# A change to a kernel

A Trainium2 kernel in raw Bass. Each change is traced through the code before it is run; then its result is given, and at the end why.

## The inputs

From the reference program:

~~~python
D_MODEL = 1024
BATCH = 1
SEQ = 256
DEPTH = 2
GRID_W = 64
CTX_LEN = 256
HEAD_DIM = 64
N_HEADS_TOTAL = D_MODEL // HEAD_DIM
A_HEADS = N_HEADS_TOTAL // 2
A_KV_HEADS = A_HEADS // 4
A_REP = A_HEADS // A_KV_HEADS
B_HEADS = N_HEADS_TOTAL // 4
C_HEADS = N_HEADS_TOTAL // 4
DIFF_DIM = HEAD_DIM // 2
WIN_H_MAX = 8
WIN_W = 16
Q_BLOCK = 128
FFN_DIM = ((8 * D_MODEL // 3 + 127) // 128) * 128
ROPE_THETA = 10000.0
EPS = 1e-6
IN_SIZES = (A_HEADS * HEAD_DIM, A_KV_HEADS * HEAD_DIM, A_KV_HEADS * HEAD_DIM,
            B_HEADS * HEAD_DIM, B_HEADS * HEAD_DIM, B_HEADS * HEAD_DIM,
            C_HEADS * HEAD_DIM, C_HEADS * HEAD_DIM, C_HEADS * HEAD_DIM)
IN_COLS = A_HEADS * HEAD_DIM + 2 * A_KV_HEADS * HEAD_DIM + 3 * B_HEADS * HEAD_DIM + 3 * C_HEADS * HEAD_DIM
N_META = 16
BLOCK = 128
N_PAD = BLOCK - N_META
FOX_HEADS = 8
FOX_HEAD_DIM = D_MODEL // 16
FOX_WIDTH = FOX_HEADS * FOX_HEAD_DIM
GLA_HEADS = 4
GLA_WIDTH = D_MODEL // 2
GLA_DK = GLA_DV // 2
def setup_inputs(seed=0):
    out = dict(first_inputs(seed))
    for name, value in second_inputs(seed + 1).items():
        if name != "x":
            out[name + "_2"] = value
    return out
def setup_inputs(seed=0):
    import zlib
    import numpy as np
    out = dict(_drawn_inputs(seed))
    spreads = {}
    factors = {'g_norm1': 8.0,
     'gq_a': 8.0,
     'gk_a': 8.0,
     'gq_b': 8.0,
     'gk_b': 8.0,
     'rpb_b': 8.0,
     'gq_c': 8.0,
     'gk_c': 8.0,
     'lambda_q1': 6.446,
     'lambda_k1': 5.477,
     'lambda_q2': 5.983,
     'lambda_k2': 3.208,
     'g_subln': 22.815,
     'g_norm2': 5.505,
     'conv_b': 5.971,
     'g_gla_out_2': 95.966,
     'g_post_ffn1_2': 24.032,
     'g_pre_ffn2_2': 22.549,
     'g_post_ffn2_2': 45.577,
     'w_alpha_up_2': 4.149,
     'b_alpha_2': 8.0,
     'b_f_2': 64.0,
     'g_pre_ffn1_2': 8.0,
     'g_pre_mix_2': 8.0,
     'g_post_mix_2': 26.657}
    for name, (base, spread) in spreads.items():
        noise = np.random.default_rng([zlib.crc32(name.encode()), seed]).standard_normal(out[name].shape)
        drawn = base * np.exp(spread * noise) if base else spread * noise
        out[name] = __import__('jax').numpy.asarray(drawn.astype(out[name].dtype))
    for name, factor in factors.items():
        out[name] = (out[name] * factor).astype(out[name].dtype)
    return out
~~~

## The kernel

This version passes the check below. Parts that the changes do not touch are left out, as marked.

~~~python
import math
from contextlib import ExitStack
import numpy as np
import concourse.bass as bass
from concourse import mybir
F32 = mybir.dt.float32
F32R = mybir.dt.float32r
I32 = mybir.dt.int32
ALU = mybir.AluOpType
ACT = mybir.ActivationFunctionType
AX = mybir.AxisListType
P = 128
D = 1024
KT = D // P
FT = 22
TX = 256
TC = 256
T1 = TX + TC
NMETA = 16
T2 = NMETA + TX
# ... lines 21 to 23 left out
CH = KT * P
ADA_RING = 8
AHEAD = 3
GROUP = 3
# ... lines 28 to 49 left out
    at, n = {("c", 0): 0, ("c_ctx", 0): 8}, 16
# ... lines 51 to 62 left out
class Step:
    def __init__(self, i, k, unroll):
        self.i, self.k, self.unroll, self.j = i, k, unroll, i * unroll + k
    def over(self, base, d):
        return self.i * (self.unroll // d) + (base + self.k) // d
def steps(eng, n, unroll, peel=0, tail=0):
    turns = n // unroll
    if turns - peel < 2:
        peel = turns
# ... lines 72 to 85 left out
        self.name, self.source, self.n, self.tiles, self.n0, self.g0 = name, source, n, tiles, n0, g0
def plan():
# ... lines 88 to 97 left out
    stages, n0, g0 = {}, 0, 0
    for name, source, n, tiles in spec:
        stages[name] = Stage(name, source, n, tiles, n0, g0)
        n0 += n
        g0 += tiles
# ... lines 103 to 110 left out
def build_program(nc, io):
# ... lines 112 to 114 left out
    with ctx:
        top = [0]
        def sb(name, shape, dtype=F32, at=None):
            size = 4 * int(np.prod(shape[1:]))
            size = -(-size // 32) * 32
            if at is None:
                at = top[0]
                top[0] += size
            return nc.alloc_sbuf_tensor_at(name, [P] + list(shape[1:]), dtype, offset=base + at)
        slab_bytes = 212832
        slab = ctx.enter_context(nc.sbuf_tensor("slab", [P, slab_bytes // 4], F32))
        base = nc.sbuf_base - slab_bytes if nc.sbuf_base >= slab_bytes else 0
        xT = sb("xT", [P, KT, T1])
# ... lines 128 to 133 stand in the diff
        ident = sb("ident", [P, P])
        ones = sb("ones", [P, P])
        cols = sb("cols", [P, n_rows])
        eps_col = sb("eps_col", [P, 1])
# ... lines 138 to 140 left out
        lam = sb("lam", [P, 2, 8])
        ada_sel = sb("ada_sel", [P, 2])
        silu_c = sb("silu_c", [P, KT, 2])
        hmax = sb("hmax", [P, 2, 2])
        hsum = sb("hsum", [P, 4, 2])
        hinv = sb("hinv", [P, 4, 2])
# ... lines 147 to 152 stand in the diff
        first_top = top[0]
        top[0] = ffn_top
        nsq0 = sb("nsq0", [P, KT, T2])
        nrstd0 = sb("nrstd0", [P, 3, T2])
        assert top[0] <= first_top
        top[0] = arena
# ... lines 159 to 163 left out
        top[0] = arena
        c_turn = sb("c_turn", [P, 2, 4, P])
        top[0] = arena + 4 * T1 * (FT - 2)
        products_a = sb("products_a", [P, 2, 512])
        top[0] = arena + 4 * T1 * (2 * FT - 4)
        weights_a = sb("weights_a", [P, 2, CH])
        assert top[0] == ffn_top
        weights_b = nc.alloc_sbuf_tensor_at("weights_b", [P, 2, CH], F32, offset=base + h_at)
        products_b = nc.alloc_sbuf_tensor_at("products_b", [P, 2, 512], F32, offset=base + h_at + 8 * CH)
        top[0] = arena
        rows_in = sb("rows_in", [P, n_rows // P, P])
        top[0] = arena
        qkL = nc.alloc_sbuf_tensor_at("qkL", [P, 13, T1], F32R, offset=base + top[0])
# ... lines 177 to 212 left out
        silu2 = sb("silu2", [P, 2, T2])
        act32b = sb("act32b", [P, 2, T2])
# ... lines 215 to 263 left out
        ps = ctx.enter_context(nc.psum_tensor("ps", [P, 8, BANK], F32))
        def sem(name):
            return ctx.enter_context(nc.semaphore(name))
# ... lines 267 to 269 left out
        weights_loaded = [sem(f"weights_loaded{slot}") for slot in range(2)]
# ... lines 271 to 281 left out
        bank_free = [sem(f"bank_free{b}") for b in range(4)]
# ... lines 283 to 296 left out
        lam_prod = sem("lam_prod")
        lam_sum = sem("lam_sum")
        lam_exp = sem("lam_exp")
        mod_ready = sem("mod_ready")
        sq_ready = sem("sq_ready")
# ... lines 302 to 307 stand in the diff
        last_pair = sem("last_pair")
        t_ready = sem("t_ready")
        hh_ready = sem("hh_ready")
        h_ready = sem("h_ready")
        x_ready = sem("x_ready")
# ... lines 313 to 333 left out
        pair_l = sem("pair_l")
# ... lines 335 to 412 left out
        before = None
# ... lines 414 to 422 left out
        order = sorted(norms.values(), key=lambda n: n.idx)
        split_before, post_before = {}, {}
# ... lines 425 to 465 left out
        PAIRS = (6, 7, 0, 1, 2, 3, 4, 5)
# ... lines 467 to 491 left out
        def head_tiles(l):
            tq = T1 if l == 0 else TX
# ... lines 494 to 514 left out
        S = stages
        pair0 = {"up0": 0, "up1": FT, "up1_0": 2 * FT, "up2_0": 3 * FT, "up1_1": 4 * FT, "up2_1": 5 * FT}
# ... lines 517 to 526 left out
        def _(sp):
# ... lines 528 to 536 left out
            for st in stages.values():
                w = io[st.source[0]][st.source[1]]
                first = st.source[2] if len(st.source) > 2 else 0
                down = st.name.startswith("down")
                for s in steps(sp, st.n, 12 if down else RING):
                    if st.n0 == 0 and s.j < EARLY:
                        continue
                    slot = (st.n0 + s.k) % RING
                    sp.wait_ge(l_split, st.n0 + s.j + 1)
                    if down:
                        part = s.k % 3
                        size = DOWN_PARTS[part] * P
                        src = w[bass.ds(s.over(0, 3), 1), :, part * CH:part * CH + size].rearrange("o p c -> (o p) c")
                    else:
                        size = CH
                        src = w[bass.ds(s.j + first, 1)].rearrange("o p c -> (o p) c")
                    sp.dma_start(raw[:, slot, 0:size], src).then_inc(raw_loaded[slot], 16)
# ... lines 554 to 559 left out
        def _(pool):
            pool.dma_start(ident[:], io["ident"]).then_inc(tables_loaded, 16)
            for half in range(2):
                ks = slice(KT // 2 * half, KT // 2 * (half + 1))
                for dst, name in ((xT[:, ks, X0:T1], "xT"), (xT[:, ks, 0:TC], "ctxT")):
                    pool.dma_start(dst, io[name].rearrange("(k p) t -> p k t", p=P)[:, ks]).then_inc(x_loaded[half], 16)
            for l in range(2):
                def swap_keys():
                    pool.wait_ge(qk_low, N_HEADT * l + 1)
                    for dst, src in ((swapH, qkH), (swapL, qkL)):
                        pool.dma_start(dst[0:64, :], src[64:128, 8, :]).then_inc(swap_ready, 16)
                        pool.dma_start(dst[64:128, :], src[0:64, 8, :]).then_inc(swap_ready, 16)
# ... lines 572 to 580 left out
                else:
                    pool.wait_ge(h_ready, 8 * (2 * l + 1))
# ... lines 583 to 603 left out
                if l == 0:
# ... lines 605 to 607 left out
                    for j in range(2, NADA):
                        weights = weights_a if j < SUM_EARLY else weights_b
                        if j == SUM_EARLY:
                            up = stages["up0"]
                            pool.wait_ge(chunk_used, RING + up.n0 + up.n)
                        pool.wait_ge(c_summed, 2 * (j - 1))
                        pool.dma_start(weights[:, j % 2, :], io["w_ada"][1, j]).then_inc(weights_loaded[j % 2], 16)
            pool.wait_ge(h_ready, 24)
            pool.dma_start(xT[:, :, X2:X0], io["metaT"].rearrange("(k p) t -> p k t", p=P)).then_inc(meta_loaded, 16)
            for l in range(2):
                pool.wait_ge(y_ready, y_tiles[f"down1_{l}"] + 8)
                for dst, name in ((mask[:, T2 - P:T2], "causal"), (lmask[:], "lmask"), (wal[32:48], "wal%d" % l)):
                    src = io["w_alpha"][l].rearrange("r (t c) -> r t c", c=P) if name.startswith("wal") else io[name]
                    pool.dma_start(dst, src).then_inc(mix_tables, 16)
# ... lines 622 to 628 left out
                pool.memset(mask[:, 0:T2 - P], 0.0).then_inc(pool_set, 1)
        @block.tensor
        def _(pe):
            def product(out, a_h, a_l, b_h, b_l, start, stop):
# ... lines 633 to 641 stand in the diff
                    pe.wait_ge(bank_free[bank], (st.g0 + c) // 4 + 1)
                for k in ks:
# ... lines 644 to 657 stand in the diff
                    slot, bank = (st.n0 + s.k) % RING, (st.g0 + s.k) % 4
                    pe.wait_ge(l_split, RING + st.n0 + s.j + 1)
                    pe.wait_ge(bank_free[bank], s.over(st.g0, 4) + 1)
                    first = latest if latest and isinstance(s.j, int) and s.j == 0 else {}
                    order = [k for k in range(KT) if k not in first] + sorted(first)
# ... lines 663 to 670 stand in the diff
                    if after:
                        after(s)
            def token_major(st, tiles, hook):
                for i, (j, w) in enumerate(groups(st)):
                    slot, banks = (st.n0 + j) % RING, [(st.g0 + j + i) % 4 for i in range(w)]
                    pe.wait_ge(l_split, RING + st.n0 + j + w)
                    for b, bank in enumerate(banks):
                        pe.wait_ge(bank_free[bank], (st.g0 + j + b) // 4 + 1)
                    for t, t0 in enumerate(tiles):
                        out = ps[:, banks[t // 2 if w == 2 else 0], (t % (4 // w)) * w * P:(t % (4 // w) + 1) * w * P]
                        for k in range(KT):
                            b_h, b_l = wh[:, slot:slot + w, k * P:(k + 1) * P], wl[:, slot:slot + w, k * P:(k + 1) * P]
                            last = product(out, hH[:, k, t0:t0 + P], hL[:, k, t0:t0 + P], b_h, b_l, k == 0, k == KT - 1)
# ... lines 684 to 697 left out
            def widen(s):
# ... lines 699 to 704 left out
                    last.then_inc(c_turned, 1)
            def fold_sums():
                pe.wait_ge(fold_ready, 1)
                pe.wait_ge(c_summed, 2 * NADA)
# ... lines 709 to 715 stand in the diff
                    if part == 0:
                        pe.wait_ge(bank_free[bank], s.i + (st.g0 + s.k // 3) // 4 + 1)
                    for k in range(DOWN_PARTS[part]):
# ... lines 719 to 726 stand in the diff
                pe.matmul(ps[:, 5, 0:n.T], ones[:], n.nrstd[:, 0, 0:n.T], start=True, stop=False)
                pe.wait_ge(sq_ready, 8 * n.idx + 8)
                pe.matmul(ps[:, 5, 0:n.T], ones[:], n.nsq[:, 1, 0:n.T], start=False, stop=True).then_inc(ss_ready, 1)
            def late_norm(n):
# ... lines 731 to 734 left out
            def pair_attention(l):
                def scores(st):
# ... lines 737 to 744 left out
                    if st.bias:
                        for c in range(2):
                            last = pe.matmul(ps[:, b + c, 0:TX], ident[:], st.bias[c], start=False, stop=True,
# ... lines 748 to 758 left out
                def values(st):
# ... lines 760 to 765 left out
                    if st.first and st.idx >= 4:
                        pe.wait_ge(pair_l, 6 * l + st.idx - 3)
# ... lines 768 to 775 left out
                n, tq = len(run), T1 if l == 0 else TX
# ... lines 777 to 808 left out
            for l in range(2):
                tq = T1 if l == 0 else TX
# ... lines 811 to 813 left out
                else:
                    pe.wait_ge(silu_c_ready, 1)
                    for j in range(ADA_FIRST):
                        g, slot = j // 4, j % ADA_RING
                        if j % 4 == 0 and g >= 2:
                            pe.wait_ge(ada_row_ready, g - 1)
                        pe.wait_ge(ada_loaded[slot], 16 * (j // ADA_RING + 1))
# ... lines 821 to 852 left out
                def rotated(i):
# ... lines 854 to 858 left out
                    pe.matmul(ps[:, rot_bank(l, i), 0:TX], blocks[:, 2, :], qk[:, tiles[i][0], 0:TX], start=True, stop=True).then_inc(rot_ready, 1)
# ... lines 860 to 875 left out
                for i in range(GROUP, N_HEADT):
                    st, s, bank, (_, _, _, _, T) = head_chunk(l, i)
                    slot = (st.n0 + s.j) % RING
                    pe.wait_ge(l_split, RING + st.n0 + s.j + 1)
                    pe.wait_ge(bank_free[bank], (st.g0 + s.j) // 4 + 1)
                    for k in range(KT):
                        last = product(ps[:, bank, 0:T], *tile_w(slot, k), hH[:, k, 0:T], hL[:, k, 0:T], k == 0, k == KT - 1)
# ... lines 883 to 896 left out
                    pe.wait_ge(*after_tile(S[f"v{l}"], t))
                pe.wait_ge(qk_low, N_HEADT * (l + 1))
                pe.wait_ge(swap_ready, 64 * (l + 1))
                pe.wait_ge(bias_ready, l + 1)
# ... lines 901 to 912 stand in the diff
                st, n = S[f"mix_{l}"], norms["pre_mix", l]
                def dense(ci):
                    kind, di = ORDER[ci]
                    slot = (st.n0 + ci) % RING
                    pe.wait_ge(l_split, RING + st.n0 + ci + 1)
                    if kind != "dense":
                        out_tiles(kind, di, slot)
                        return
                    bank = di if di < 4 else di % 2
                    if di < 4:
                        pe.wait_ge(bank_free[bank], (st.g0 + di) // 4 + 1)
# ... lines 924 to 926 left out
                    for k in range(KT):
                        last = product(ps[:, bank, lo:T2], *tile_w(slot, k), hH[:, k, lo:T2], hL[:, k, lo:T2], k == 0, k == KT - 1)
                        if ci == GROUP and k == 5:
                            late_norm(n)
                    last.then_inc(chunk_used, 1)
                def out_tiles(kind, j, slot):
                    high, low = (foxHL[:, 0:4], foxHL[:, 4:8]) if kind == "fox" else (glaH[:], glaL[:])
# ... lines 934 to 991 left out
                def pairwise(lhs, rhs):
                    for h in range(4):
                        p0, t = (h % 2) * 64, h // 2
# ... lines 995 to 999 left out
                def meta_pairs(lhs, rhs, at):
                    for h in range(4):
                        p0, t = (h % 2) * 64, h // 2
# ... lines 1003 to 1006 left out
                def cross():
                    pe.wait_ge(xlev_ready, 8 * l + 1)
                    pe.wait_ge(lev_read, 8 * l + 1)
                    for h in range(4):
                        p0, t = (h % 2) * 64, h // 2
# ... lines 1012 to 1080 left out
                        if lev < 4 and l == 0:
                            meta_pairs(x, x, lev)
                        pairwise(x, x)
            for l in range(2):
# ... lines 1085 to 1092 stand in the diff
                mix(l)
                lo = late_lo(l)
                pe.wait_ge(mix_evicted, MIX_DENSE * (l + 1))
                pe.wait_ge(out_evicted, 16 * l + 14)
                feature_major(S[f"out_{l}"], T2, (actH2, actL2), peel=1, lo=lo,
                              latest={k: ((merge_h, 8 * l + k + 1), (merge_l, 8 * l + k + 1)) for k in range(KT)})
# ... lines 1099 to 1101 left out
        def _(act):
            links = [0]
            def link(ins):
                links[0] += 1
                ins.then_inc(act_chain, 1)
                act.wait_ge(act_chain, links[0])
            def split(st, s, ahead=AHEAD):
                base = st.n0 + ahead
                if isinstance(s.j, int) and base + s.j >= n_chunks:
                    return
                slot = (base + s.k) % RING
                act.wait_ge(raw_loaded[slot], s.over(base, RING) * 16 + 16)
                act.wait_ge(chunk_used, base + s.j + 1)
                act.activation(wh[:, slot, :], raw[:, slot, :], ACT.Copy).then_inc(h_split, 1)
# ... lines 1116 to 1121 left out
            def modulated(n):
                base = 8 * split_before[n.idx]
                for k in range(KT):
                    act.wait_ge(t_ready, base + k + 1)
# ... lines 1126 to 1128 left out
                    ins.then_inc(hh_ready, 1)
            def root(n):
                act.wait_ge(ss_ready, n.idx + 1)
                act.activation(n.rstd, ps[:, 5, n.lo:n.T], ACT.Ln, bias=eps_col[:]).then_inc(ln_ready, 1)
                act.wait_ge(ln_ready, n.idx + 1)
                act.activation(n.rstd, n.rstd, ACT.Exp, scale=-0.5).then_inc(root_ready, 1)
            def gained(n, k):
                act.activation(hH[:, k, n.lo:T2], xs(k, n.lo), ACT.Copy, scale=col(n.which, n.layer, k)).then_inc(hh_ready, 1)
# ... lines 1137 to 1154 left out
            def pair_attention(l):
                tq = T1 if l == 0 else TX
# ... lines 1157 to 1163 left out
                def round_pair(st):
                    act.wait_ge(pair_pv, st.g + 1)
                    act.activation(hH[:, st.p, 0:tq], ps[:, st.bank, 0:tq], ACT.Copy).then_inc(pair_h, 1)
                def squares(st):
# ... lines 1168 to 1171 left out
                    act.activation(csq, ps[:, st.bank, 0:tq], ACT.Square).then_inc(diff_sq, 1)
# ... lines 1173 to 1175 left out
                for i in range(n + 7):
                    if 3 <= i < n + 3:
                        copy_even(run[i - 3])
                    if 7 <= i < n + 7 and run[i - 7].last and run[i - 7].diff:
                        st = run[i - 7]
                        act.wait_ge(diff_ms, 2 * l + st.idx + 1)
                        act.activation(crs, ps[:, st.bank, 0:tq], ACT.Ln, bias=eps_col[:]).then_inc(diff_ln, 1)
# ... lines 1183 to 1193 left out
                    if 8 <= i and i - 8 < n and run[i - 8].last and run[i - 8].diff:
                        st = run[i - 8]
                        act.wait_ge(diff_n, 2 * l + st.idx + 1)
                        act.activation(hH[:, st.p, 0:tq], csum[:, 0:tq], ACT.Copy).then_inc(diff_h, 1)
            def silus(st, p0, lo):
                def round_act(s, back, j):
                    act.wait_ge(act32_ready, p0 + j + 1)
                    act.activation(actH2[:, bass.ds(j, 1), lo:].rearrange("p a t -> p (a t)"), act32b[:, back % 2, lo:],
                                   ACT.Copy).then_inc(actH_ready, 1)
                for s in steps(act, st.n, RING, peel=1):
                    bank = (st.g0 + s.k) % 4
                    if not presplit(st, s, st):
# ... lines 1206 to 1212 stand in the diff
                round_act(None, FT - 1, FT - 1)
            def values_to_sbuf(st, dst, tiles, after):
                for which, (j, w) in enumerate(groups(st)):
                    for i in range(w):
                        split(st, Step(0, j + i, RING))
                    act.wait_ge(chunk_used, RING + st.n0 + j + w)
                    for i in range(w):
                        bank, t0, tn = (st.g0 + j + i) % 4, i * 2, min(4 // w, tiles - i * 2)
                        act.activation(dst[:, t0:t0 + tn, j * P:(j + w) * P],
                                       ps[:, bank, 0:tn * w * P].rearrange("p (t c) -> p t c", c=w * P),
                                       ACT.Copy).then_inc(bank_free[bank], 1)
                    after(which)
# ... lines 1225 to 1342 left out
            for l in range(2):
# ... lines 1344 to 1355 left out
                tq = T1 if l == 0 else TX
# ... lines 1357 to 1382 left out
                for i in range(N_HEADT):
# ... lines 1384 to 1388 left out
                    if i == 2:
                        act.activation(qk[:, t, 0:T], ps[:, bank, 0:T], ACT.Copy).then_inc(bank_free[bank], 1)
# ... lines 1391 to 1420 left out
                p0 = pair0[f"up{l}"]
# ... lines 1422 to 1425 left out
                for s in steps(act, st.n, RING, peel=1):
                    bank, r, part = (st.g0 + s.k) % 4, (s.k // 2) % 2, s.k % 2
                    pair = s.over(0, 2)
# ... lines 1429 to 1458 left out
            for l in range(2):
                def ffn(which):
                    up, dn = f"up{which}_{l}", f"down{which}_{l}"
# ... lines 1462 to 1465 left out
                    for s in steps(act, st.n, 12, peel=2 * (st.n0 + st.n == n_chunks)):
                        split(st, s)
                        if s.k % 3 == 2:
# ... lines 1469 to 1473 left out
                            act.activation(y2[:, tile, lo:].rearrange("p a t -> p (a t)"), ps[:, bank, lo:T2], ACT.Copy,
                                           scale=gains2[:, l, 2 * which - 2, tile]).then_inc(bank_free[bank], 1)
# ... lines 1476 to 1486 left out
                for s in steps(act, st.n, RING):
# ... lines 1488 to 1491 left out
                    act.activation(one(y2)(s), ps[:, bank, lo:T2], ACT.Copy,
                                   scale=gains2[:, l, 1, bass.ds(s.j, 1)]).then_inc(bank_free[bank], 1)
# ... lines 1494 to 1502 left out
        def _(dve):
            links = [0]
            def link(ins):
                links[0] += 1
                ins.then_inc(dve_chain, 1)
                dve.wait_ge(dve_chain, links[0])
            def split(st, s, ahead=AHEAD):
                base = st.n0 + ahead
                if isinstance(s.j, int) and base + s.j >= n_chunks:
                    return
                slot = (base + s.k) % RING
                dve.wait_ge(h_split, base + s.j + 1)
# ... lines 1515 to 1522 left out
            def add_square(n):
# ... lines 1524 to 1529 left out
                ins = dve.tensor_tensor(n.nrstd[:, 0, n.lo:T], n.nsq[:, 0, n.lo:T] if k == 1 else n.nrstd[:, 0, n.lo:T],
# ... lines 1531 to 1537 left out
            def transition(p, n=None, st=None):
                g0 = 8 * post_before[p.idx]
                dve.wait_ge(root_ready, p.idx + 1)
                def scaled(k):
                    dve.tensor_tensor(p.nh32[:, k, p.lo:], y2[:, k, p.lo:], p.rstd, ALU.mult).then_inc(post_t, 1)
                def added(k):
                    dve.wait_ge(post_t, g0 + k + 1)
                    dve.tensor_tensor(xs(k, p.lo), p.nh32[:, k, p.lo:], xs(k, p.lo), ALU.add).then_inc(x_tile, 1)
# ... lines 1546 to 1554 left out
                dve.wait_ge(x_tile, g0 + KT)
# ... lines 1556 to 1563 left out
            def last_norm(p):
                dve.wait_ge(root_ready, p.idx + 1)
                rstd = p.rstd.unsqueeze(1).to_broadcast([P, 2, TX])
                def scaled(q):
                    t = slice(2 * q, 2 * q + 2)
                    dve.tensor_tensor(p.nh32[:, t, p.lo:], y2[:, t, p.lo:], rstd, ALU.mult).then_inc(last_scaled, 1)
                scaled(0)
                for q in range(4):
# ... lines 1572 to 1575 left out
                    dve.tensor_tensor(xT[:, t, X0:T1], p.nh32[:, t, p.lo:], xT[:, t, X0:T1], ALU.add).then_inc(last_pair, 1)
            def rest(n, k):
                dve.wait_ge(hh_ready, 8 * split_before[n.idx] + k + 1)
                dve.scalar_tensor_tensor(hL[:, k, n.lo:T2], xs(k, n.lo), col(n.which, n.layer, k), hH[:, k, n.lo:T2].bitcast(F32), ALU.mult,
                                         ALU.subtract).then_inc(h_ready, 1)
            def scaled(n, k):
                for t0, tn, c, x0, r0 in segments(n):
                    ins = dve.scalar_tensor_tensor(n.nh32[:, k, t0:t0 + tn], xT[:, k, x0:x0 + tn],
# ... lines 1584 to 1586 left out
            def shifted(n, k):
                base = 8 * split_before[n.idx]
                dve.wait_ge(t_ready, base + k + 1)
                dve.wait_ge(hh_ready, base + k + 1)
                for t0, tn, c, _, _ in segments(n):
                    ins = dve.scalar_tensor_tensor(hL[:, k, t0:t0 + tn], n.nh32[:, k, t0:t0 + tn],
                                                   mod[:, (24 if n.which else 0) + k, c:c + 1],
                                                   hH[:, k, t0:t0 + tn].bitcast(F32), ALU.add, ALU.subtract)
                ins.then_inc(h_ready, 1)
# ... lines 1596 to 1604 left out
            def sum_chunk(c, loads, slot, vectors, weights, products):
                dve.wait_ge(weights_loaded[slot], 16 * loads)
                for v in vectors:
                    if not (isinstance(c, int) and c == 0 and v == 0):
                        dve.wait_ge(c_summed, 2 * c + v)
                    for g in range(2):
                        last = dve.scalar_tensor_tensor(products[:, g, :], weights[:, slot, 512 * g:512 * g + 512], 1.0,
                                                        c_wide[:, v, :], ALU.mult, ALU.mult, accum_out=c_sums[:, g, bass.ds(2 * c + v, 1)])
                    last.then_inc(c_summed, 1)
            def add_gated(st, l, gate, T, unroll, then, between=None):
                per = unroll // 4 if unroll == 12 else 1
                for s in steps(dve, st.n, unroll, peel=2):
# ... lines 1617 to 1621 left out
                    t = s.over(0, 3) if per == 3 else s.j
                    bank = (st.g0 + (s.k // 3 if per == 3 else s.k)) % 4
                    wait_tile(st, s)
                    segs = ((0, TX, 0, X0), (TX, TC, 1, 0)) if T == T1 else ((0, TX, 0, X0),)
                    for t0, tn, c, x0 in segs:
# ... lines 1627 to 1632 stand in the diff
                dve.sem_inc(x_ready, 8)
            def largest(st):
                dve.wait_ge(pair_s, st.g + 1)
                dve.tensor_reduce(hmax[:, st.g % 2, :], ps[:, st.scores:st.scores + 2, 0:st.nk], AX.X, ALU.max,
                                  negate=True).then_inc(pair_max, 1)
            def pair_attention(l):
                tq = T1 if l == 0 else TX
                crs = rtmp[:, 1].rearrange("p a t -> p (a t)")[:, 0:tq]
                run = pair_steps(l)
                n = len(run)
                for i in range(n + 7):
                    if 9 <= i and i - 9 < n and run[i - 9].last and run[i - 9].diff:
                        st = run[i - 9]
                        dve.wait_ge(diff_h, 2 * l + st.idx + 1)
                        dve.tensor_tensor(hL[:, st.p, 0:tq], csum[:, 0:tq], hH[:, st.p, 0:tq].bitcast(F32),
# ... lines 1648 to 1660 left out
                    if 5 <= i < n + 5 and run[i - 5].last and not run[i - 5].diff:
                        st = run[i - 5]
                        dve.wait_ge(pair_h, 6 * l + st.idx - 1)
                        dve.tensor_tensor(hL[:, st.p, 0:tq], ps[:, st.bank, 0:tq], hH[:, st.p, 0:tq].bitcast(F32),
                                          ALU.subtract).then_inc(pair_l, 1)
# ... lines 1666 to 1670 left out
            def mix(l):
# ... lines 1672 to 1674 left out
                def halves(v, c0, n, b):
# ... lines 1676 to 1694 left out
                def decays(lev):
                    b = 1 << lev
                    dve.wait_ge(xlev_ready, 8 * l + lev + 1)
                    for c0, n in spans(lev):
                        lo, up = halves(cb[:], c0, n, b)
                        dlo, dup = halves(dec[:, 0], c0, n, b)
                        mid = lo[:, :, :, b - 1:b].to_broadcast([P, 2, n // (2 * b), b])
# ... lines 1702 to 1731 left out
                def edges():
# ... lines 1733 to 1737 left out
                    dve.tensor_tensor(dec[:, 1, :, 0:P], ends[1].to_broadcast([P, 2, P]), cb[:, :, 144:272],
                                      ALU.add).then_inc(dec_in, 1)
# ... lines 1740 to 1753 left out
                def evict_out(pos, kind, j):
                    for o in range(2):
# ... lines 1756 to 1770 left out
                        dve.tensor_tensor(y2[:, t, late:], y2[:, t, late:], gates[:, 8 + t, late:], ALU.add).then_inc(merge_y, 1)
# ... lines 1772 to 1776 left out
                def evict(pos):
# ... lines 1778 to 1784 left out
                    src, scale = ps[:, bank, lo:T2], 1.0
# ... lines 1786 to 1801 left out
                    dve.scalar_tensor_tensor(dst, src, scale, rstd_mix[:, lo:], ALU.mult, ALU.mult).then_inc(mix_evicted, 1)
# ... lines 1803 to 1899 left out
            for l in range(2):
# ... lines 1901 to 1922 left out
                def first_modulation(g):
                    dve.wait_ge(ada_turned, g + 1)
                    pair, r, gain = slice(2 * g, 2 * g + 2), row["b_ada", 0], row["g_norm1", 0] + 2 * g
# ... lines 1926 to 1963 left out
                def head_roped(i):
                    t, which = tiles[i][0], tiles[i][3]
# ... lines 1966 to 1971 left out
                    dve.tensor_tensor(qk[:, t, 0:TX], rtmp[:, b, 0], rtmp[:, b, 1], ALU.add).then_inc(roped, 1)
# ... lines 1973 to 2015 left out
                if l == 0:
# ... lines 2017 to 2021 left out
                    dve.tensor_reduce(fold[:], ident[:].rearrange("p (s f) -> p f s", s=2), AX.X, ALU.add).then_inc(fold_ready, 1)
                tq = T1 if l == 0 else TX
# ... lines 2024 to 2040 left out
                p0 = pair0[f"up{l}"]
                segs = tq // TX
                def rest_act(back, j):
                    dve.wait_ge(actH_ready, p0 + j + 1)
                    one = (slice(None), bass.ds(j, 1), slice(0, tq))
                    dve.tensor_tensor(actL[one].rearrange("p a t -> p (a t)"), act32[:, back % 2, 0:tq],
                                      actH[one].rearrange("p a t -> p (a t)").bitcast(F32), ALU.subtract).then_inc(actL_ready, 1)
                for s in steps(dve, st.n, RING, peel=1, tail=1 - l):
                    bank, r, part = (st.g0 + s.k) % 4, (s.k // 2) % 2, s.k % 2
                    pair = s.over(0, 2)
# ... lines 2051 to 2056 left out
                    dve.scalar_tensor_tensor(y[:, :, 1:TX], v[:, :, 0:TX - 1], cols[:, bass.ds(pair + w0, 1)],
                                             y[:, :, 1:TX], ALU.mult, ALU.add).then_inc(conv_tap, 1)
                    dve.wait_ge(conv_tap, g + 1)
                    ins = dve.scalar_tensor_tensor(y[:, :, 0:TX - 1], v[:, :, 1:TX], cols[:, bass.ds(pair + w0 + 88, 1)],
                                                   y[:, :, 0:TX - 1], ALU.mult, ALU.add)
                    ins.then_inc(bank_free[bank], 1)
# ... lines 2063 to 2067 left out
                    if part == 1:
# ... lines 2069 to 2074 left out
                        dve.wait_ge(silu_ready, p0 + pair + 1)
# ... lines 2076 to 2078 left out
                add_gated(S[f"down{l}"], l, 40, tq, 12, then=last_rest if l else in_down, between=None if l else sum_in_down)
# ... lines 2080 to 2086 left out
            link(last)
            dve.wait_ge(root_ready, norms["pre_ffn1", 0].idx + 1)
            for l in range(2):
                def ffn(which):
                    st = S[f"up{which}_{l}"]
                    p0 = pair0[st.name]
                    rstd, lo = norms[f"pre_ffn{which}", l].rstd, norms[f"pre_ffn{which}", l].lo
                    def rest_act(back, j):
                        dve.wait_ge(actH_ready, p0 + j + 1)
                        one = (slice(None), bass.ds(j, 1), slice(lo, T2))
                        dve.tensor_tensor(actL2[one].rearrange("p a t -> p (a t)"), act32b[:, back % 2, lo:],
                                          actH2[one].rearrange("p a t -> p (a t)").bitcast(F32),
                                          ALU.subtract).then_inc(actL_ready, 1)
                    for s in steps(dve, st.n, RING, peel=1):
                        if not presplit(st, s, st):
                            split(st, s)
# ... lines 2103 to 2119 stand in the diff
                    for s in steps(dve, 24, 12, peel=2):
                        if s.j == 23:
                            add_square(norms[f"post_ffn{which}", l])
                        split(S[f"down{which}_{l}"], s)
                        if s.k % 3 == 2 and 8 <= s.j < 23:
                            add_square(norms[f"post_ffn{which}", l])
# ... lines 2126 to 2128 left out
                for s in steps(dve, 8, RING, peel=2):
# ... lines 2130 to 2173 left out
def laid_out(a):
# ... lines 2175 to 2201 left out
    both = lambda w: np.stack([packed(w[l]) for l in range(2)])
# ... lines 2203 to 2218 left out
    for which in (1, 2):
# ... lines 2220 to 2222 left out
def kernel(**inputs):
# ... lines 2224 to 2228 left out
    for name, a in {**laid_out(given), **constant_tables()}.items():
        a = np.ascontiguousarray(a)
        arrays[f"in_{name}"] = a
        io[name] = nc.dram_tensor(f"in_{name}", a.shape, mybir.dt.from_np(a.dtype), kind="ExternalInput").ap()
    io["out"] = nc.dram_tensor("out_x", (D, TX), F32, kind="ExternalOutput").ap()
# ... lines 2234 to 2236 left out
~~~

## The check

Each version is built for the chip and then run in the instruction-level simulator with its race detector on. The run must end, and the outputs must be finite and agree with the reference within bounds. A version can fail by a data race, a semaphore race, a deadlock, NaN or inf, wrong values, a read of memory that it has not written, or a refusal by the build. The simulator fills memory that was never written with NaN and refuses most reads of bytes that still belong to an earlier tile.

## Change 1, to the kernel above

~~~diff
--- before.py
+++ after.py
@@ -128,6 +128,7 @@
         h_at = top[0]
         hH = sb("hH", [P, KT, T1], F32R)
         hL = sb("hL", [P, KT, T1], F32R)
+        hHL = nc.alloc_sbuf_tensor_at("hHL", [P, 2, KT, T1], F32R, offset=base + h_at)
         raw = sb("raw", [P, RING, CH])
         wh = sb("wh", [P, RING, CH], F32R)
         wl = sb("wl", [P, RING, CH], F32R)
@@ -147,6 +148,7 @@
         arena = top[0]
         actH = sb("actH", [P, FT, T1], F32R)
         actL = sb("actL", [P, FT, T1], F32R)
+        actHL = nc.alloc_sbuf_tensor_at("actHL", [P, 2, FT, T1], F32R, offset=base + arena)
         ffn_top = top[0]
         conv = sb("conv", [P, 2, 2, T1])
         act32 = sb("act32", [P, 2, T1])
@@ -302,6 +304,8 @@
         sq_added = sem("sq_added")
         ss_ready = sem("ss_ready")
         sum_ready = sem("sum_ready")
+        gate_scaled = sem("gate_scaled")
+        value_scaled = sem("value_scaled")
         root_ready = sem("root_ready")
         x_tile = sem("x_tile")
         last_scaled = sem("last_scaled")
@@ -633,9 +637,16 @@
                 pe.matmul(out, a_h, b_h, start=start, stop=False)
                 pe.matmul(out, a_h, b_l, start=False, stop=False)
                 return pe.matmul(out, a_l, b_h, start=False, stop=stop)
+            def product_wide(bank, a_h, a_l, both, high, start, stop):
+                if start:
+                    pe.matmul(ps[:, bank, :], a_h, both, start=True, stop=False)
+                last = pe.matmul(ps[:, bank, 0:TX], a_l, high, start=False, stop=False)
+                if not start:
+                    last = pe.matmul(ps[:, bank, :], a_h, both, start=False, stop=stop)
+                return last
             def tile_w(slot, t):
                 return wh[:, slot, t * P:(t + 1) * P], wl[:, slot, t * P:(t + 1) * P]
-            def first_group(st, high, low, base, src=(hH, hL), lo=0, T=T2, ks=range(KT)):
+            def first_group(st, high, low, base, src=(hH, hL), lo=0, T=T2, ks=range(KT), wide=False):
                 tiles = [((st.n0 + c) % RING, (st.g0 + c) % 4) for c in range(GROUP)]
                 for c, (slot, bank) in enumerate(tiles):
                     pe.wait_ge(l_split, RING + st.n0 + c + 1)
@@ -644,14 +655,16 @@
                     pe.wait_ge(high, base + k + 1)
                     for slot, bank in tiles:
                         w_h, w_l = tile_w(slot, k)
-                        pe.matmul(ps[:, bank, lo:T], w_h, src[0][:, k, lo:T], start=k == 0, stop=False)
-                        pe.matmul(ps[:, bank, lo:T], w_l, src[0][:, k, lo:T], start=False, stop=False)
+                        out = ps[:, bank, 0:TX] if wide else ps[:, bank, lo:T]
+                        pe.matmul(out, w_h, src[0][:, k, lo:T], start=k == 0, stop=False)
+                        pe.matmul(out, w_l, src[0][:, k, lo:T], start=False, stop=wide and k == KT - 1)
                     pe.wait_ge(low, base + k + 1)
                     for slot, bank in tiles:
-                        last = pe.matmul(ps[:, bank, lo:T], tile_w(slot, k)[0], src[1][:, k, lo:T], start=False, stop=k == KT - 1)
+                        out = ps[:, bank, TX:2 * TX] if wide else ps[:, bank, lo:T]
+                        last = pe.matmul(out, tile_w(slot, k)[0], src[1][:, k, lo:T], start=wide and k == 0, stop=k == KT - 1)
                         if k == KT - 1:
                             last.then_inc(chunk_used, 1)
-            def feature_major(st, T, src=(hH, hL), peel=0, after=None, skip=0, mid=None, lo=0, latest=None):
+            def feature_major(st, T, src=(hH, hL), peel=0, after=None, skip=0, mid=None, lo=0, latest=None, wide=False):
                 for s in steps(pe, st.n, RING, peel=max(peel, skip > 0)):
                     if isinstance(s.j, int) and s.j < skip:
                         continue
@@ -663,8 +676,12 @@
                     for k in order:
                         for ready, count in first.get(k, ()):
                             pe.wait_ge(ready, count)
-                        last = product(ps[:, bank, lo:T], *tile_w(slot, k), src[0][:, k, lo:T], src[1][:, k, lo:T],
-                                       k == order[0], k == order[-1])
+                        if wide:
+                            last = product_wide(bank, *tile_w(slot, k), hHL[:, :, k, lo:T], src[0][:, k, lo:T],
+                                                k == order[0], k == order[-1])
+                        else:
+                            last = product(ps[:, bank, lo:T], *tile_w(slot, k), src[0][:, k, lo:T], src[1][:, k, lo:T],
+                                           k == order[0], k == order[-1])
                         if mid and isinstance(s.j, int) and s.j == skip and k == 5:
                             late_norm(mid)
                     last.then_inc(chunk_used, 1)
@@ -709,7 +726,7 @@
                 for g in range(2):
                     last = pe.matmul(ps[64 * g:64 * g + 64, 7, 0:2 * NADA], fold[:], c_sums[:, g, :], start=True, stop=True)
                 last.then_inc(ada_turned, 1)
-            def down(st, T, src, p0, lo=0):
+            def down(st, T, src, p0, lo=0, wide=False):
                 for s in steps(pe, st.n, 12):
                     slot, bank, part = (st.n0 + s.k) % RING, (st.g0 + s.k // 3) % 4, s.k % 3
                     pe.wait_ge(l_split, RING + st.n0 + s.j + 1)
@@ -719,8 +736,12 @@
                         kk = 8 * part + k
                         if s.k < 3 and (kk == 0 or kk >= FT - 2):
                             pe.wait_ge(actL_ready, p0 + (FT - 2 if kk == 0 else kk + 1))
-                        last = product(ps[:, bank, lo:T], *tile_w(slot, k), src[0][:, kk, lo:T], src[1][:, kk, lo:T],
-                                       kk == 0, kk == FT - 1)
+                        if wide:
+                            last = product_wide(bank, *tile_w(slot, k), actHL[:, :, kk, lo:T], src[0][:, kk, lo:T],
+                                                kk == 0, kk == FT - 1)
+                        else:
+                            last = product(ps[:, bank, lo:T], *tile_w(slot, k), src[0][:, kk, lo:T], src[1][:, kk, lo:T],
+                                           kk == 0, kk == FT - 1)
                     last.then_inc(chunk_used, 1)
             def norm(n):
                 pe.wait_ge(sq_added, (KT - 2) * (n.idx + 1))
@@ -901,12 +922,12 @@
                 next(attention, None)
                 pe.wait_ge(pair_l, 6 * l + 5)
                 pe.wait_ge(diff_l, 2 * (l + 1))
-                feature_major(S[f"out{l}"], tq, peel=1, after=None if l else widen, latest={PAIRS[-1]: ((pair_l, 6 * (l + 1)),)})
+                feature_major(S[f"out{l}"], tq, peel=1, wide=l == 1, after=None if l else widen, latest={PAIRS[-1]: ((pair_l, 6 * (l + 1)),)})
                 n = norms["n2", l]
                 norm(n)
                 first_group(S[f"up{l}"], hh_ready, h_ready, 8 * split_before[n.idx], T=tq)
                 feature_major(S[f"up{l}"], tq, skip=GROUP)
-                down(S[f"down{l}"], tq, (actH, actL), pair0[f"up{l}"])
+                down(S[f"down{l}"], tq, (actH, actL), pair0[f"up{l}"], wide=l == 1)
                 if l == 0:
                     fold_sums()
             def mix(l):
@@ -1085,8 +1106,9 @@
                 def ffn(which):
                     n = norms[f"pre_ffn{which}", l]
                     up, dn = f"up{which}_{l}", f"down{which}_{l}"
-                    first_group(S[up], hh_ready, h_ready, 8 * split_before[n.idx], lo=n.lo)
-                    feature_major(S[up], T2, skip=GROUP, mid=n, lo=n.lo)
+                    wide = which == 2 and l == 1
+                    first_group(S[up], hh_ready, h_ready, 8 * split_before[n.idx], lo=n.lo, wide=wide)
+                    feature_major(S[up], T2, skip=GROUP, mid=n, lo=n.lo, wide=wide)
                     down(S[dn], T2, (actH2, actL2), pair0[up], lo=n.lo)
                     late_norm(norms[f"post_ffn{which}", l])
                 ffn(1)
@@ -1206,7 +1228,10 @@
                         split(st, s)
                     pair = s.over(0, 2)
                     if s.k % 2 == 0:
-                        act.wait_ge(bank_free[bank], s.over(st.g0, 4) + 2)
+                        if st.name == "up2_1":
+                            act.wait_ge(gate_scaled, pair + 1)
+                        else:
+                            act.wait_ge(bank_free[bank], s.over(st.g0, 4) + 2)
                         act.activation(silu2[:, (s.k // 2) % 2, lo:], silu2[:, (s.k // 2) % 2, lo:], ACT.Silu).then_inc(silu_ready, 1)
                     elif not (isinstance(pair, int) and pair == 0):
                         round_act(s, s.k // 2 + 1, pair - 1)
@@ -1627,6 +1652,9 @@
                         x = xT[:, bass.ds(t, 1), x0:x0 + tn].rearrange("p a t -> p (a t)")
                         g = mod[:, bass.ds(t + gate, 1), c:c + 1].rearrange("p a c -> p (a c)")
                         last = dve.scalar_tensor_tensor(x, ps[:, bank, t0:t0 + tn], g, x, ALU.mult, ALU.add)
+                    if l == 1:
+                        link(last)
+                        last = dve.scalar_tensor_tensor(x, ps[:, bank, TX:2 * TX], g, x, ALU.mult, ALU.add)
                     last.then_inc(bank_free[bank], 1)
                     then(t)
                 dve.drain()
@@ -2103,17 +2131,32 @@
                         pair = s.over(0, 2)
                         bank, r = (st.g0 + s.k) % 4, (s.k // 2) % 2
                         wait_tile(st, s)
+                        wide = which == 2 and l == 1
+                        halves = ps[:, bank, 0:TX], ps[:, bank, TX:2 * TX]
                         if s.k % 2 == 0:
-                            dve.tensor_tensor(silu2[:, r, lo:], ps[:, bank, lo:T2], rstd,
-                                              ALU.mult).then_inc(bank_free[bank], 1)
+                            if wide:
+                                dve.scalar_tensor_tensor(silu2[:, r, lo:], halves[0], 1.0, halves[1], ALU.mult,
+                                                         ALU.add).then_inc(bank_free[bank], 1)
+                                dve.wait_ge(bank_free[bank], s.over(st.g0, 4) + 2)
+                                dve.tensor_tensor(silu2[:, r, lo:], silu2[:, r, lo:], rstd, ALU.mult).then_inc(gate_scaled, 1)
+                            else:
+                                dve.tensor_tensor(silu2[:, r, lo:], ps[:, bank, lo:T2], rstd,
+                                                  ALU.mult).then_inc(bank_free[bank], 1)
                             continue
                         if not (isinstance(pair, int) and pair < 2):
                             dve.wait_ge(actL_ready, p0 + pair - 1)
-                        dve.tensor_tensor(act32b[:, r, lo:], ps[:, bank, lo:T2], rstd,
-                                          ALU.mult).then_inc(bank_free[bank], 1)
+                        if wide:
+                            dve.scalar_tensor_tensor(act32b[:, r, lo:], halves[0], 1.0, halves[1], ALU.mult,
+                                                     ALU.add).then_inc(bank_free[bank], 1)
+                        else:
+                            dve.tensor_tensor(act32b[:, r, lo:], ps[:, bank, lo:T2], rstd,
+                                              ALU.mult).then_inc(bank_free[bank], 1)
                         if not (isinstance(pair, int) and pair == 0):
                             rest_act(s.k // 2 + 1, pair - 1)
                         dve.wait_ge(bank_free[bank], s.over(st.g0, 4) + 2)
+                        if wide:
+                            dve.tensor_tensor(act32b[:, r, lo:], act32b[:, r, lo:], rstd, ALU.mult).then_inc(value_scaled, 1)
+                            dve.wait_ge(value_scaled, pair + 1)
                         dve.wait_ge(silu_ready, p0 + pair + 1)
                         dve.tensor_tensor(act32b[:, r, lo:], act32b[:, r, lo:], silu2[:, r, lo:], ALU.mult).then_inc(act32_ready, 1)
                     rest_act(FT - 1, FT - 1)
~~~

### Trace

1. Hunks in diff order.
 - `hHL` is a new name at `h_at`, and `actHL` is a new name at `arena`. Both are F32R.
 - `gate_scaled` and `value_scaled` are two new semaphores.
 - `product_wide` is new. It writes all 512 columns of a bank, plus columns 0:256.
 - `first_group` gains `wide`: high products go to columns 0:256 and low products to 256:512, each with its own `start`.
 - `feature_major` and `down` gain `wide` and use `hHL` and `actHL`.
 - `out1` and `down1` become wide. `up2_1` becomes wide in both `first_group` and `feature_major`.
 - ScalarE waits on `gate_scaled` for `up2_1`.
 - `add_gated` adds a second VectorE instruction over `TX:2 * TX` for l == 1.
 - The VectorE part of `ffn` adds the two halves, then scales by `rstd`.

2. Do the aliases cover the right bytes? `hH` takes 4·8·512 = 16384 bytes, a multiple of 32, so `hL` starts at `h_at + 16384`. That is the stride of `hHL`'s second dimension. `actH` takes 4·22·512 = 45056 = 32·1408 bytes, so `actL` starts at `arena + 45056`, which is `actHL[:, 1]`. No slab bytes are added. The dtype is the same F32R, and the writers are those of `hH`, `hL`, `actH` and `actL`.

3. Operand shapes in `product_wide`. `hHL[:, :, k, 0:TX]` is [P, 2, 256], or 512 moving elements, into 512 output columns of one 2 KiB bank. `token_major` already passes a two-level moving operand `wh[:, slot:slot + w, ...]` into a flat output. Partition stepping remains in dim 0 alone. For `up2_1`, lo:T2 must be 256 wide, so lo must be 16. The value of `n.lo` is on a left-out line; `last_norm` pairs `p.lo:` with a TX-wide broadcast for the last post norm, which agrees with 16.

4. Flags in `product_wide`.
 - At the first k, `a_h, both, start=True` clears the bank's bits and sets all 512 columns. Then `a_l, high` adds into 0:256.
 - At a middle k, both instructions have start=False and add.
 - At the last k, `a_h, both` comes last and carries `stop`. It is also the returned instruction, so `chunk_used` follows the last matmul.
 - In `down`, kk runs over 22 tiles in three parts. Only kk = 0 starts, so the later parts accumulate. One start per bank is sound here.

5. Waits for `out1`. `latest` holds only `PAIRS[-1]` = 5, placed last in `order`. Its `pair_l` wait of 6·1+6 = 12 precedes the product reading both halves. The earlier waits `pair_l` 11 and `diff_l` 4 cover the others. For `down1`, `actL_ready` waits come before kk = 0, 20 and 21, and `actL` is written after `actH` through `actH_ready`.

6. `add_gated` at l == 1. The result needed is x + g·(left + right). The first instruction adds g·left, `link(last)` waits for its completion, the second adds g·right, and only then does `bank_free` rise. T is TX, so `segs` has one entry and x, g and c are the right ones. Does `link`, a Python counter, break inside a hardware loop? `down1` has 24 // 12 = 2 turns with peel=2, so `turns - peel < 2` makes it static. For `out1`, RING is left out, but `slot = (n0 + s.k) % RING` under unroll 12 and `(g0 + s.k) % 4` under unroll RING need RING to divide 12 and be a multiple of 4. That gives at most 8 / 4 = 2 turns, again static. One input is PSUM and one is SBUF, so the operands are legal.

7. `first_group` with wide, run by hand for one bank, chunk 0 of `up2_1`.
 - k = 0 high: `pe.matmul(out, w_h, ..., start=k == 0)` on columns 0:256 clears the whole bank's bits, writes, and sets bits 0:256.
 - k = 0 w_l: adds into 0:256.
 - k = 0 low: `start=wide and k == 0` is True on columns 256:512.

8. Does the second start touch the left half? The Trainium skill's PSUM page states that a `first_mm` matmul clears the written bits of the whole 2 KiB bank in the quadrants it writes, whichever columns it outputs, and leaves the data. So bits 0:256 are now clear although the k = 0 sum stands there.
 - k = 1 high: `w_h` on 0:256 with start=False finds clear bits and overwrites. The k = 0 terms w_h·h_h and w_l·h_h are lost.
 - k = 1 w_l, and k = 2 to 7: bits are set again, so these add. The left half ends as the sum over k = 1..7.
 - Right half: all 8 low terms are present, but they are only small corrections.

 This happens in each of the GROUP = 3 banks: gate 0, value 0 and gate 1. Matmuls complete in program order, so it is certain on every schedule. On a chip the result is finite.

9. Size of the error. One of eight feature tiles is missing from two gates and one value. Activation pairs 0 and 1 of 22 are wrong at tens of percent. They feed every output tile of `down2_1`, whose post-norm gain is scaled by 45.577. The hi/lo split products aim at near fp32 accuracy, so an error of several percent in this branch should stand far outside the bounds.

10. VectorE in `ffn`, wide. `dve.scalar_tensor_tensor(silu2[:, r, lo:], halves[0], 1.0, halves[1], ...)` has both tensor inputs in PSUM. The same page says VectorE may take at most one tensor input from PSUM, and a second is read as zeros with no error reported. On that account the low half is dropped, which again gives finite wrong values, though smaller ones. Whether the builder refuses two PSUM inputs is not shown, so refusal remains an open alternative.

11. Ordering of the new VectorE steps. The gate sum increments `bank_free`, VectorE waits `s.over(st.g0, 4) + 2`, scales, and increments `gate_scaled`; ScalarE waits for `pair + 1` before Silu. The value side waits on `bank_free`, then `value_scaled` at `pair + 1`, then `silu_ready`. Each count rises once per pair in one stage only. Both halves are read by the instruction that frees the bank. No race or cycle appears.

12. Weighing. The certain fault is the second `start=True` in one bank, which discards the k = 0 sums of three chunks. The two-PSUM-input instruction is a second fault: wrong values under the stated behaviour, or a refusal if the build checks it. Forecast: the run should end with finite outputs that miss the reference, with a build refusal as the main alternative.

Verdict before the run: it gives wrong values (chance of passing: 3 in 100).

### Result

The version was refused by the build.

~~~text
AssertionError: scalar_tensor_tensor: in0 and in1 cannot both be in PSUM; an instruction reads at most one non-scalar input from PSUM (copy one to SBUF first)
  line 2277, in kernel: build_program(nc, io)
  line 1527, in build_program: @block.vector
  line 2177, in _: ffn(2)
  line 2138, in ffn: dve.scalar_tensor_tensor(silu2[:, r, lo:], halves[0], 1.0, halves[1], ALU.mult,
~~~

## Trying a fix

Step 10 found this: line 2138's `in0` and `in1` are `halves[0]` and `halves[1]`, both PSUM, and its open alternative, refusal, occurred. The `act32b` sum repeats the slip. One half needs an ordered SBUF copy. Step 8's second start also needs curing, through `product_wide`.

~~~diff
--- before.py
+++ after.py
@@ -654,13 +654,16 @@
                 for k in ks:
                     pe.wait_ge(high, base + k + 1)
-                    for slot, bank in tiles:
-                        w_h, w_l = tile_w(slot, k)
-                        out = ps[:, bank, 0:TX] if wide else ps[:, bank, lo:T]
-                        pe.matmul(out, w_h, src[0][:, k, lo:T], start=k == 0, stop=False)
-                        pe.matmul(out, w_l, src[0][:, k, lo:T], start=False, stop=wide and k == KT - 1)
+                    if not wide:
+                        for slot, bank in tiles:
+                            w_h, w_l = tile_w(slot, k)
+                            pe.matmul(ps[:, bank, lo:T], w_h, src[0][:, k, lo:T], start=k == 0, stop=False)
+                            pe.matmul(ps[:, bank, lo:T], w_l, src[0][:, k, lo:T], start=False, stop=False)
                     pe.wait_ge(low, base + k + 1)
                     for slot, bank in tiles:
-                        out = ps[:, bank, TX:2 * TX] if wide else ps[:, bank, lo:T]
-                        last = pe.matmul(out, tile_w(slot, k)[0], src[1][:, k, lo:T], start=wide and k == 0, stop=k == KT - 1)
+                        if wide:
+                            last = product_wide(bank, *tile_w(slot, k), hHL[:, :, k, lo:T], src[0][:, k, lo:T],
+                                                k == 0, k == KT - 1)
+                        else:
+                            last = pe.matmul(ps[:, bank, lo:T], tile_w(slot, k)[0], src[1][:, k, lo:T], start=False, stop=k == KT - 1)
                         if k == KT - 1:
                             last.then_inc(chunk_used, 1)
@@ -1230,5 +1233,5 @@
                     if s.k % 2 == 0:
                         if st.name == "up2_1":
-                            act.wait_ge(gate_scaled, pair + 1)
+                            act.wait_ge(gate_scaled, pair * 2 + 2)
                         else:
                             act.wait_ge(bank_free[bank], s.over(st.g0, 4) + 2)
@@ -2136,6 +2139,8 @@
                         if s.k % 2 == 0:
                             if wide:
-                                dve.scalar_tensor_tensor(silu2[:, r, lo:], halves[0], 1.0, halves[1], ALU.mult,
-                                                         ALU.add).then_inc(bank_free[bank], 1)
+                                dve.tensor_copy(silu2[:, r, lo:], halves[1]).then_inc(gate_scaled, 1)
+                                dve.wait_ge(gate_scaled, pair * 2 + 1)
+                                dve.tensor_tensor(silu2[:, r, lo:], halves[0], silu2[:, r, lo:],
+                                                  ALU.add).then_inc(bank_free[bank], 1)
                                 dve.wait_ge(bank_free[bank], s.over(st.g0, 4) + 2)
                                 dve.tensor_tensor(silu2[:, r, lo:], silu2[:, r, lo:], rstd, ALU.mult).then_inc(gate_scaled, 1)
@@ -2147,6 +2152,8 @@
                             dve.wait_ge(actL_ready, p0 + pair - 1)
                         if wide:
-                            dve.scalar_tensor_tensor(act32b[:, r, lo:], halves[0], 1.0, halves[1], ALU.mult,
-                                                     ALU.add).then_inc(bank_free[bank], 1)
+                            dve.tensor_copy(act32b[:, r, lo:], halves[1]).then_inc(value_scaled, 1)
+                            dve.wait_ge(value_scaled, pair * 2 + 1)
+                            dve.tensor_tensor(act32b[:, r, lo:], halves[0], act32b[:, r, lo:],
+                                              ALU.add).then_inc(bank_free[bank], 1)
                         else:
                             dve.tensor_tensor(act32b[:, r, lo:], ps[:, bank, lo:T2], rstd,
@@ -2157,5 +2164,5 @@
                         if wide:
                             dve.tensor_tensor(act32b[:, r, lo:], act32b[:, r, lo:], rstd, ALU.mult).then_inc(value_scaled, 1)
-                            dve.wait_ge(value_scaled, pair + 1)
+                            dve.wait_ge(value_scaled, pair * 2 + 2)
                         dve.wait_ge(silu_ready, p0 + pair + 1)
                         dve.tensor_tensor(act32b[:, r, lo:], act32b[:, r, lo:], silu2[:, r, lo:], ALU.mult).then_inc(act32_ready, 1)
~~~

Each sum now reads one PSUM half and an SBUF copy. `gate_scaled` and `value_scaled` rise twice per pair, with waits at `pair * 2 + 1` and `pair * 2 + 2`; `bank_free` still rises once, after both halves are read. `product_wide` leaves one start per bank. The low wait moves ahead of the high products without creating a cycle. The remaining risk is the untested wide operands and the left-out values of `lo` and RING; passing is likely. Chance of passing: 80 in 100.

The patched version read memory that it had not written, or went out of bounds.

~~~text
RuntimeError: Attempt to read data for sbuf tensor hHL_52 (id: 10) accessed memory that's potentially conflicting with
  - hH_50 (line 123, 
~~~

### A second try, on top of the first

The first refusal is gone: the build succeeds and the run reaches reads of the wide operands, where a fault hidden by it now shows. The message refuses a read through `hHL` because its memory may conflict with `hH`, allocated through line 123 in `sb`; the rest is cut. Change 1 allocates `hHL` as a second tensor at `h_at`, over `hH` and `hL`. The split instructions write through those two names, while `product_wide` reads through `hHL`, which nothing has written. Equal addresses, as step 2 counted, do not make these one tensor. A repair must make writers and wide readers share one allocation: `hH` and `hL` become the two slices of `hHL`, with the same offsets and size. `actHL` has the same slip in `down1` and gets the same cure.

~~~diff
--- before.py
+++ after.py
@@ -127,7 +127,6 @@
         xT = sb("xT", [P, KT, T1])
         h_at = top[0]
-        hH = sb("hH", [P, KT, T1], F32R)
-        hL = sb("hL", [P, KT, T1], F32R)
-        hHL = nc.alloc_sbuf_tensor_at("hHL", [P, 2, KT, T1], F32R, offset=base + h_at)
+        hHL = sb("hHL", [P, 2, KT, T1], F32R)
+        hH, hL = hHL[:, 0], hHL[:, 1]
         raw = sb("raw", [P, RING, CH])
         wh = sb("wh", [P, RING, CH], F32R)
@@ -147,7 +146,6 @@
         hinv = sb("hinv", [P, 4, 2])
         arena = top[0]
-        actH = sb("actH", [P, FT, T1], F32R)
-        actL = sb("actL", [P, FT, T1], F32R)
-        actHL = nc.alloc_sbuf_tensor_at("actHL", [P, 2, FT, T1], F32R, offset=base + arena)
+        actHL = sb("actHL", [P, 2, FT, T1], F32R)
+        actH, actL = actHL[:, 0], actHL[:, 1]
         ffn_top = top[0]
         conv = sb("conv", [P, 2, 2, T1])
~~~

Reads and writes now pass through one tensor, so the wide operands read bytes written under their own handle. Sizes stay 32768 and 90112 bytes per partition, so later offsets hold. The new risk is slicing a view again, with `bass.ds` or `bitcast`, and left-out uses that need a tensor handle; staging tensors still overlap parts of both regions. The changed sums have yet to be compared with the reference, but passing is more likely than not. Chance of passing: 77 in 100.

The patched version passed the check.

The run bears out both cures under the check: sums with one PSUM input, and one tensor behind the narrow and wide names. It was not run on a chip. No run tested the `product_wide` hunk or the `actHL` hunk alone, so neither is proven singly. The second try changes no address, size, instruction or wait in the printed code. It only puts the same bytes under one tensor, so it satisfies the simulator's check on whose bytes are read and does not mend a wrong address. The wide products stay; in the first three chunks of `up2_1`, the high products no longer run ahead of the low wait.

## Why change 1 failed

The builder allows an instruction one non-scalar input in PSUM; the rule comes from its assertion, and the Trainium skill's PSUM page gives VectorE the same limit. Before the change the eviction lines in `ffn` multiplied one PSUM slice by `rstd`, which the builder accepts.

The fault behind it has its own rule: the simulator refuses most reads of bytes that belong to another tensor, even when the addresses are the intended ones. Before the change PE read `hH` and `hL` under the names that their writers used.

On a chip. The build refuses this version, so no program exists and nothing reaches a chip.

The trace in hindsight. Step 10 found the exact instruction and the one-input rule, but followed it to zeros read in place of the low half and left refusal as "an open alternative"; step 12 then ranked wrong values first. The forecast took it as likelier that an operand the rules do not allow would still be built. The PSUM page describes what the chip does with a second PSUM input, so it did not settle what the builder does. A builder that checks the rule refuses before any value is computed.

Step 2 checked the offsets, dtype and writers of the aliases and stopped there. It did not ask under which tensor the bytes are written and under which they are read, and the first try's run was refused on that point.

Steps 7 and 8 named a further fault, the second start on columns 256:512. Its effect was not run here. The patched version has a single start per bank, over all 512 columns. Step 8's rule agrees with the PSUM page, and the error size in step 9 remains an unrun estimate.

To carry over. When a change splits a PSUM result into two parts and recombines them on VectorE, count the tensor inputs of each new instruction that lie in PSUM. Two of them are refused by the builder, and that refusal ranks ahead of any wrong value found elsewhere. When a change adds another tensor over existing bytes, check also that each reader takes its bytes through the tensor that wrote them: matching offsets do not satisfy the simulator.
